# A change to a kernel

A Trainium2 kernel in raw Bass. Each change is traced through the code before it is run; then its result is given, and at the end why.

## The inputs

From the reference program:

~~~python
D_MODEL = 2048
BATCH = 1
SEQ = 128
DEPTH = 2
DEC_BATCH = 1
DEC_SEQ = 128
PAST_LEN = 128
GRID_W = 64
HEAD_DIM = 128
H_A = 6
H_B = 6
KV_B = 2
REP_B = H_B // KV_B
G_C = 4
C_GROUP = 128
W_A = H_A * HEAD_DIM
W_B = H_B * HEAD_DIM
W_C = G_C * C_GROUP
MIX_WIDTH = W_A + W_B + W_C
NA_ROWS = 8
NA_COLS = 16
WIN = 128
BLK = 128
CHUNK = 128
D_FF = -(-8 * D_MODEL // (3 * 256)) * 256
N_MOD = 6
ROPE_BASE = 10000.0
NORM_EPS = 1e-6
ATTN_SCALE = HEAD_DIM ** -0.5
Q_A = 0
K_A = Q_A + W_A
V_A = K_A + W_A
Q_B = V_A + W_A
K_B = Q_B + W_B
V_B = K_B + KV_B * HEAD_DIM
U_C = V_B + KV_B * HEAD_DIM
V_C = U_C + W_C
IN_WIDTH = V_C + W_C
kernel_name = 'hybrid_prefix_diffusion_step'
_drawn_inputs = setup_inputs
def setup_inputs(seed: int = 0) -> dict:
    key = jax.random.key(seed)
    ks = jax.random.split(key, 26)
    def nrm(k, shape, s):
        return jax.random.normal(k, shape, jnp.float32) * s
    D = D_MODEL
    return {
        'x_prompt': nrm(ks[0], (BATCH, SEQ, D), 1.0),
        'x_sample': nrm(ks[1], (DEC_BATCH, DEC_SEQ, D), 1.0),
        'cache_a_k': nrm(ks[2], (DEC_BATCH, DEPTH, H_A, PAST_LEN, HEAD_DIM), 1.0),
        'cache_a_v': nrm(ks[3], (DEC_BATCH, DEPTH, H_A, PAST_LEN, HEAD_DIM), 1.0),
        'cache_b_k': nrm(ks[4], (DEC_BATCH, DEPTH, KV_B, PAST_LEN, HEAD_DIM), 1.0),
        'cache_b_v': nrm(ks[5], (DEC_BATCH, DEPTH, KV_B, PAST_LEN, HEAD_DIM), 1.0),
        'c': nrm(ks[6], (DEC_BATCH, D), 1.0),
        'c_ctx': nrm(ks[7], (D,), 1.0),
        'mod_w': nrm(ks[8], (DEPTH, D, N_MOD * D), 0.5 * D ** -0.5),
        'mod_b': nrm(ks[9], (DEPTH, N_MOD * D), 0.02),
        'norm_mix_pre': 1.0 + nrm(ks[10], (DEPTH, D), 0.05),
        'norm_mix_post': 1.0 + nrm(ks[11], (DEPTH, D), 0.05),
        'norm_ffn_pre': 1.0 + nrm(ks[12], (DEPTH, D), 0.05),
        'norm_ffn_post': 1.0 + nrm(ks[13], (DEPTH, D), 0.05),
        'w_in': nrm(ks[14], (DEPTH, D, IN_WIDTH), D ** -0.5),
        'w_out': nrm(ks[15], (DEPTH, MIX_WIDTH, D), MIX_WIDTH ** -0.5),
        'rpb_a': nrm(ks[16], (DEPTH, H_A, 2 * NA_ROWS - 1, 2 * NA_COLS - 1), 0.3),
        'sink_b': nrm(ks[17], (DEPTH, KV_B, REP_B), 1.0),
        'gmlp_ln_g': 1.0 + nrm(ks[18], (DEPTH, W_C), 0.05),
        'gmlp_ln_b': nrm(ks[19], (DEPTH, W_C), 0.02),
        'gmlp_w': nrm(ks[20], (DEPTH, G_C, CHUNK, CHUNK), CHUNK ** -0.5),
        'gmlp_b': 1.0 + nrm(ks[21], (DEPTH, G_C, CHUNK), 0.1),
        'w_gate': nrm(ks[22], (DEPTH, D, D_FF), D ** -0.5),
        'w_up': nrm(ks[23], (DEPTH, D, D_FF), D ** -0.5),
        'w_down': nrm(ks[24], (DEPTH, D_FF, D), D_FF ** -0.5),
    }
def setup_inputs(seed=0):
    import zlib
    import numpy as np
    out = dict(_drawn_inputs(seed))
    spreads = {}
    factors = {'norm_mix_post': 2.707,
     'norm_ffn_post': 2.92,
     'rpb_a': 5.05,
     'sink_b': 8.0,
     'gmlp_ln_g': 4.256,
     'gmlp_ln_b': 8.0,
     'cache_b_k': 2.89}
    for name, (base, spread) in spreads.items():
        noise = np.random.default_rng([zlib.crc32(name.encode()), seed]).standard_normal(out[name].shape)
        drawn = base * np.exp(spread * noise) if base else spread * noise
        out[name] = __import__('jax').numpy.asarray(drawn.astype(out[name].dtype))
    for name, factor in factors.items():
        out[name] = (out[name] * factor).astype(out[name].dtype)
    return out
~~~

## The kernel

This version passes the check below. Parts that the changes do not touch are left out, as marked.

~~~python
from contextlib import ExitStack
import numpy as np
import concourse.bass as bass
from concourse import mybir
F32 = mybir.dt.float32
F32R = mybir.dt.float32r
ALU = mybir.AluOpType
ACT = mybir.ActivationFunctionType
AX_X = mybir.AxisListType.X
P = 128
D = 2048
KD = D // P
DEPTH = 2
CH = 512
ND = D // CH
NH = 6
KVB = 2
GC = 4
W_IN = 4608
W_INC = W_IN // CH
Q_A, K_A, V_A, Q_B, K_B, V_B, U_C, V_C = 0, 768, 1536, 2304, 3072, 3328, 3584, 4096
# ... lines 22 to 24 left out
NMODC = 6 * D // CH
# ... lines 26 to 28 left out
GRID = 64
KB = 2
# ... lines 31 to 45 stand in the diff
    s += [("soft", 1), ("value", 1), ("score", 3), ("gate_c", 0), ("gate_c", 1)]
    s += [("mod",)] * (n_mods > 2)
# ... lines 48 to 53 left out
class Plan:
    def __init__(self):
        self.unit, self.mod, self.use = 0, 0, dict.fromkeys(BANKS, 0)
        self.fills, self.fill = dict.fromkeys(BANKS, 0), {}
        self.at = {}
# ... lines 59 to 63 left out
        for l in range(DEPTH):
# ... lines 65 to 88 left out
            if l + 1 < DEPTH:
                self.mark((l, "mod_pre_mix"))
                self.mods(MOD_PRE_MIX)
# ... lines 92 to 98 stand in the diff
        for b in banks:
            self.use[b] += n
# ... lines 101 to 107 left out
    def turn(self):
# ... lines 109 to 116 left out
    def gate(self, l, which):
        self.at[(l, "gate_uses", which)] = [[self.take(f"X{s}") for s in range(2)] for _ in range(ND)]
# ... lines 119 to 125 stand in the diff
            elif step[0] == "score":
                banks = [self.acc() for _ in score_banks(step[1])]
            elif step[0] == "value":
                banks = [self.turn() for _ in range(2 if step[1] < 2 else 3)] + [self.acc() for _ in range(2)]
            elif step[0] == "gate_c":
                banks = [self.acc()]
# ... lines 132 to 135 left out
def build_program(nc, a):
    plan = Plan()
# ... lines 138 to 143 stand in the diff
        def sb(name, shape, dt=F32, at=ctx):
# ... lines 145 to 164 stand in the diff
        gatev = sb("gatev", [P, KD, 2])
        ssq = sb("ssq", [P, 2, ND])
# ... lines 167 to 177 left out
        sil = sb("sil", [P, 2, CH], F32, ffn)
        xtmp = sb("xtmp", [P, 2, 4, P], F32, ffn)
# ... lines 180 to 196 stand in the diff
        msum = sb("msum", [P, 2])
        clear = sb("clear", [P, len(BANKS)])
# ... lines 199 to 205 left out
        PADW = 2 * GRID - 1
        rpb_pad = nc.dram_tensor("rpb_pad", [DEPTH * NH * 3, PADW], F32, kind="Internal").ap()
        rpb_rows = nc.dram_tensor("rpb_rows", [GRID, DEPTH * NH * 3, PADW], F32, kind="Internal").ap()
# ... lines 209 to 214 stand in the diff
        const_loaded = sem("const_loaded")
        x_loaded = sem("x_loaded")
        pad_cleared = sem("pad_cleared")
        pad_filled = sem("pad_filled")
        pad_copied = sem("pad_copied")
        att_loaded = sem("att_loaded")
        vrows_clear = sem("vrows_clear")
        silu_ready = sem("silu_ready")
        cond_ready = sem("cond_ready")
# ... lines 224 to 226 left out
        mrow_ready = sem("mrow_ready")
# ... lines 228 to 238 left out
        rope_ready = sem("rope_ready")
# ... lines 240 to 244 left out
        vn_ready = sem("vn_ready")
# ... lines 246 to 253 left out
        def mod_t(l, v):
            c = (l * 6 + v) * KD * 2
# ... lines 256 to 263 stand in the diff
        N_ATT = 12
        block = ctx.enter_context(nc.Block())
        @block.sync
        def _(sp):
            def piece(u, ph, src):
                if not (isinstance(u, int) and u * UNIT + ph < RING):
                    sp.wait_ge(lo_ready, u * UNIT + (ph - RING + 1))
                sp.dma_start(raw[:, ph % RING], src.rearrange("(t p) n -> p t n", p=P)).then_inc(
                    raw_landed[ph % RING], 16)
# ... lines 273 to 310 stand in the diff
                            chunk(i + u, a["w_down"][l], c0 * CH, i * CH)
                    else:
                        for i in range(ND):
                            chunk(u, a["w_down"][l], c0 * CH, i * CH, 2 * n, 2 * n * i)
# ... lines 315 to 321 stand in the diff
        def _(pool):
            own = [0]
            def link(ins):
                own[0] += 1
                ins.then_inc(pool_own, 1)
                pool.wait_ge(pool_own, own[0])
            def load(dst, src, s):
                pool.dma_start(dst, src).then_inc(s, 16)
# ... lines 330 to 354 left out
            for l in range(DEPTH):
# ... lines 356 to 359 left out
                load(ck[:, NH:, :], a["cache_b_k"][0, l].rearrange("h k d -> k h d"), att_loaded)
# ... lines 361 to 368 stand in the diff
                        first = (l * NH * 3 + kr - qr + 1) * PADW + GRID - 1
                        src = bass.AP(rpb_rows.tensor, first,
                                      [[DEPTH * NH * 3 * PADW - 1, GRID], [3 * PADW, NH], [1, GRID]])
                        load(bias[qr * GRID:(qr + 1) * GRID, :, kr * GRID:(kr + 1) * GRID], src, att_loaded)
                _, _, use = plan.at[(l, "win")]
                for b in ("A0", "A1"):
# ... lines 375 to 381 stand in the diff
                for i in range(2):
                    for j in range(2):
                        ins = pool.tensor_tensor(c5[:, j::2, i, :], z5[:, j::2, 1 - i, :],
                                                 sn[:, j:j + 1, i, :].broadcast_to([P, 8, 32]), ALU.mult)
# ... lines 386 to 392 stand in the diff
                for s in range(2):
# ... lines 394 to 401 left out
        def _(pe):
            def free(b, i):
# ... lines 404 to 410 stand in the diff
                    pe.wait_ge(lo_ready, u * UNIT + (ph + j + 1))
                    slot = (ph + j) % RING
                    for kb in range(KB):
                        k = j * KB + kb
                        if ready:
                            ready(k)
                        for s in range(2):
                            t = slice(s * P, (s + 1) * P)
                            for n, (xs, ws_) in enumerate([(lo, whi), (hi, wlo), (hi, whi)]):
# ... lines 420 to 434 stand in the diff
                for t in range(4):
                    mm = pe.matmul(bank["T"][:, 2 * t:2 * t + 2], mrow[:, t * P:(t + 1) * P], rsel[:],
                                   start=True, stop=True)
                mm.then_inc(filled["T"], 1)
            def turn(b, i, tiles, skip_free=False):
                free(b, i)
                for n, t in enumerate(tiles):
                    mm = pe.transpose(bank[b][:, n * P:(n + 1) * P], t, ident[:])
# ... lines 443 to 448 left out
            def xt_ready_at(l, which):
                def ready(k):
                    if k % 4 == 0:
                        pe.wait_ge(xt_ready, xt_count(l, which) - 8 + 2 * (k // 4 + 1))
                return ready
            def gates(l, which):
                pe.wait_ge(gate_ready, 2 * l + which + 1)
                for n, uses in enumerate(plan.at[(l, "gate_uses", which)]):
                    for s, (bk, i) in enumerate(uses):
# ... lines 458 to 467 stand in the diff
                        if s == 1 and b == 3:
                            pe.wait_ge(rope_ready, l + 1)
# ... lines 470 to 514 left out
                    elif kind == "gate_c":
# ... lines 516 to 520 left out
                        for g in range(GC):
                            mm = pe.matmul(bank[b][:, g * P:(g + 1) * P], wst[:, g, :],
# ... lines 523 to 532 left out
            for t in range(4):
# ... lines 534 to 549 stand in the diff
                got = attention(l)
                gates(l, 0)
                u, _, use = plan.at[(l, "out")]
# ... lines 553 to 556 left out
                with pe.Fori(0, ND // 2) as i:
                    dense(i * 2 + u, "A", i + use["A0"], xt_hi, xt_lo)
# ... lines 559 to 587 stand in the diff
                    if g == 1:
# ... lines 589 to 593 left out
                    u, _, use2 = plan.at[(l, "down", g)]
# ... lines 595 to 598 left out
                    else:
                        for i in range(ND):
                            p = "AB"[i % 2]
                            dense(u, p, use2[p + "0"] + i // 2, ht_hi, ht_lo, nk=4 * n, ph=2 * n * i, ready=hidden_ready)
# ... lines 603 to 613 stand in the diff
        def _(act):
            n_sq = [0]
            n_hi = [0]
            def split(u, ph):
                if past_end(u, ph):
                    return
                act.wait_ge(raw_landed[ph % RING], u * (16 * UNIT // RING) + 16 * (ph // RING + 1))
                if not (isinstance(u, int) and u * UNIT + ph < RING):
                    act.wait_ge(w_used, u * UNIT + (ph - RING + 1))
                act.copy(whi[:, ph % RING], raw[:, ph % RING]).then_inc(hi_ready, 1)
            def fill_of(b, i):
                act.wait_ge(filled[b], plan.fill.get((b, i), i + 1) if isinstance(i, int) else i + 1)
            def square(src, dst):
# ... lines 627 to 629 left out
                act.activation(junk[:], src, ACT.Square, accum_out=dst).then_inc(sq_ready, 1)
# ... lines 631 to 644 stand in the diff
                    act.wait_ge(x_loaded, 32)
# ... lines 646 to 671 left out
            def attention(l):
                for s in range(2):
                    if s == 0:
                        _, _, use = plan.at[(l, "win")]
# ... lines 676 to 685 stand in the diff
                        j = step[-1] if kind != "turn_ws" else 0
                        if b == "X0":
                            fill_of(b, i)
                            act.copy(dst[:, 4 * j:4 * j + 4, :], four(bank[b][:])).then_inc(freed[b], 1)
# ... lines 690 to 718 left out
                    elif kind == "turn_c":
                        s = step[1]
                        b, i = banks[0]
                        fill_of(b, i)
# ... lines 723 to 743 stand in the diff
                for i in range(ND):
                    ahead(split, u + i)
                    act.wait_ge(w_used, (u + i + 1) * UNIT)
                    for s in range(2):
                        b = f"{'AB'[i % 2]}{s}"
                        act.copy(f[:, s, i * CH:(i + 1) * CH], bank[b][:]).then_inc(freed[b], 1)
                    for s in range(2):
                        b = f"{'AB'[i % 2]}{s}"
                        act.wait_ge(freed[b], use[b] + i // 2 + 2)
# ... lines 753 to 763 stand in the diff
                            act.wait_ge(freed["B1"], i + (use["B1"] + 1))
                        for s in range(2):
                            act.activation(sil[:, s, :], bank[f"A{s}"][:], ACT.Silu).then_inc(freed[f"A{s}"], 1)
                    def hidden_high(i):
                        for s in range(2):
                            act.wait_ge(filled[f"X{s}"], i + (use[f"X{s}"] + 1))
                            act.wait_ge(x_loaded, 32)
                            act.copy(ht_hi[:, bass.ds(i * 4, 4), s * P:(s + 1) * P],
                                     four(bank[f"X{s}"][:])).then_inc(ht_hi_ready, 1)
# ... lines 773 to 787 stand in the diff
                    u, _, use2 = plan.at[(l, "down", g)]
                    for i in range(ND):
# ... lines 790 to 795 left out
                        for s in range(2):
# ... lines 797 to 799 left out
                            elif g == 2:
                                act.wait_ge(freed[b], use2[b] + i // 2 + 2)
                                square(f[:, s, i * CH:(i + 1) * CH], ssq[:, s, i:i + 1])
# ... lines 803 to 809 stand in the diff
            n_hi = [0]
            def link(ins):
                own[0] += 1
                ins.then_inc(dve_own, 1)
                dve.wait_ge(dve_own, own[0])
            def split(u, ph):
                if past_end(u, ph):
                    return
                dve.wait_ge(hi_ready, u * UNIT + (ph + 1))
                if not (isinstance(u, int) and u * UNIT + ph < RING):
                    dve.wait_ge(w_used, u * UNIT + (ph - RING + 1))
                dve.tensor_tensor(wlo[:, ph % RING], raw[:, ph % RING], whi[:, ph % RING].bitcast(F32),
# ... lines 822 to 830 stand in the diff
            def mean_square(sums, j):
# ... lines 832 to 875 left out
            def post(l, which):
# ... lines 877 to 880 left out
                for n in range(ND):
                    c = slice(n * CH, (n + 1) * CH)
                    for s in range(2):
                        ins = dve.scalar_tensor_tensor(out=f[:, s, c], in0=f[:, s, c], scalar=rstd[:, s:s + 1],
                                                       in1=gate[:, s, c], op0=ALU.mult, op1=ALU.mult)
                    link(ins)
                    for s in range(2):
                        dve.tensor_tensor(x[:, s, c], x[:, s, c], f[:, s, c], ALU.add).then_inc(x_new, 1)
            def attention(l):
# ... lines 890 to 899 stand in the diff
                        j = step[-1] if kind != "turn_ws" else 0
# ... lines 901 to 903 left out
                    elif kind == "score":
# ... lines 905 to 907 left out
                        for (b, i), heads in zip(banks, score_banks(n)):
                            fill_of(b, i)
                            k = len(heads)
                            sc = bank[b][:, 0:k * w].rearrange("p (h w) -> p h w", w=w)
# ... lines 912 to 954 left out
                    elif kind == "norm_v":
# ... lines 956 to 960 left out
                        dve.tensor_scalar(vmv[:, s, 1:2], vmv[:, s, 1:2], EPS, None, ALU.add).then_inc(vmv_ready, 1)
# ... lines 962 to 968 stand in the diff
                        fill_of(b, i)
                        for g in range(GC):
                            ug = z[:, s, U_C + g * P:U_C + (g + 1) * P]
                            c = 3 * P + 2 * KD + l * GC + g
                            ins = dve.scalar_tensor_tensor(out=ug, in0=bank[b][:, g * P:(g + 1) * P],
                                                           scalar=vcols[:, c:c + 1], in1=ug, op0=ALU.add, op1=ALU.mult)
                        ins.then_inc(freed[b], 1)
                    elif kind == "turn_c":
                        s = step[1]
# ... lines 978 to 1007 stand in the diff
                    mod_cols(i + m)
# ... lines 1009 to 1011 left out
                u, _, use = plan.at[(l, "out")]
                for i in range(ND):
                    ahead(split, u + i)
# ... lines 1015 to 1025 stand in the diff
                        for s in range(2):
                            dve.wait_ge(freed[f"A{s}"], i + (use[f"A{s}"] + 2))
                            dve.tensor_tensor(hid[:, s, :], sil[:, s, :], bank[f"B{s}"][:],
                                              ALU.mult).then_inc(freed[f"B{s}"], 1)
                    def hidden_low(i, first):
                        for s in range(2):
                            dve.wait_ge(ht_hi_ready, i * 2 + (first + s + 1))
                            t = (slice(None), bass.ds(i * 4, 4), slice(s * P, (s + 1) * P))
                            dve.tensor_tensor(ht_lo[t], four(bank[f"X{s}"][:]), ht_hi[t].bitcast(F32),
                                              ALU.subtract).then_inc(freed[f"X{s}"], 1)
# ... lines 1036 to 1053 stand in the diff
                    if g == 0:
                        gate_vector(l, 1)
                    if g == 1:
                        gates(l, 1)
                    u, _, use2 = plan.at[(l, "down", g)]
                    for i in range(ND):
# ... lines 1060 to 1065 left out
                        for s in range(2):
                            b = f"{'AB'[i % 2]}{s}"
                            if g:
                                c = slice(i * CH, (i + 1) * CH)
                                dve.tensor_tensor(f[:, s, c], f[:, s, c], bank[b][:], ALU.add).then_inc(freed[b], 1)
                post(l, 1)
# ... lines 1072 to 1078 stand in the diff
_OUTS = [(1, 128, 2048), (1, 128, 2048), (1, 2, 6, 128, 128), (1, 2, 6, 128, 128), (1, 2, 2, 128, 128), (1, 2, 2, 128, 128)]
def constants():
# ... lines 1081 to 1084 left out
    for axis, pos in enumerate((t // GRID, t % GRID)):
        ang = pos.astype(np.float32)[:, None] * freqs[None, :]
        rope[:, 0, axis, 0] = rope[:, 0, axis, 1] = np.cos(ang)
        rope[:, 1, axis, 0] = -np.sin(ang)
        rope[:, 1, axis, 1] = np.sin(ang)
# ... lines 1090 to 1097 stand in the diff
        "c_zero": np.zeros((DEPTH * NH * 3, 2 * GRID - 1), np.float32),
    }
# ... lines 1100 to 1113 left out
~~~

## The check

Each version is built for the chip and then run in the instruction-level simulator with its race detector on. The run must end, and the outputs must be finite and agree with the reference within bounds. A version can fail by a data race, a semaphore race, a deadlock, NaN or inf, wrong values, a read of memory that it has not written, or a refusal by the build. The simulator fills memory that was never written with NaN and refuses most reads of bytes that still belong to an earlier tile.

## Change 1, to the kernel above

~~~diff
--- before.py
+++ after.py
@@ -31,15 +31,17 @@
 UNIT = KD // KB
 RING = 4
 LEAD = 4
+IN_ONE = {1: range(0, 4), 5: range(4, 8)}
+IN_FIRST, IN_SECOND = {3: range(0, 4)}, {3: range(4, 8)}
 MOD_INIT = 8
-MOD_ATT = [4, 1]
-MOD_PRE_FFN = [3, 0]
+MOD_ATT = [3, 2]
+MOD_PRE_FFN = [4, 0]
 MOD_FFN = [True, False]
-MOD_PRE_MIX = 3
+MOD_PRE_MIX = 2
 BANKS = ["A0", "A1", "B0", "B1", "M", "X0", "X1", "T"]
 def attention_steps(n_mods):
-    s = [("turn", 0, b) for b in range(5)] + [("score", 0)] + [("turn_ws",)] + [("score", 1)]
-    s += [("turn_ck", b) for b in range(2)] + [("mod",)] * (n_mods > 0)
+    s = [("turn", 0, b) for b in range(5)] + [("score", 0), ("turn_ws",), ("turn_ck", 0), ("turn_ck", 1)]
+    s += [("score", 1)] + [("mod",)] * (n_mods > 0)
     s += [("norm_v", 0), ("norm_v", 1)]
     s += [("turn", 1, b) for b in range(5)] + [("soft", 0), ("value", 0), ("score", 2)]
     s += [("mod",)] * (n_mods > 1)
@@ -92,7 +94,6 @@
     def mark(self, key):
         self.at[key] = (self.unit, self.mod, dict(self.use))
     def mods(self, n):
-        self.unit += n
         self.mod += n
         self.takes(["M", "T"], n)
     def takes(self, banks, n):
@@ -119,7 +120,7 @@
     def attention(self, l):
         uses = []
         for step in attention_steps(MOD_ATT[l]):
-            mine = (self.unit, self.mod)
+            mine = self.mod
             banks = []
             if step[0] in ("turn", "turn_ck", "turn_ws", "turn_c"):
                 banks = [self.turn()]
@@ -138,6 +139,8 @@
     TOTAL = plan.unit * UNIT
     xin = [a["x_prompt"][0], a["x_sample"][0]]
     xout = [a["out_0"][0], a["out_1"][0]]
+    def four(ap):
+        return ap.rearrange("p (t c) -> p t c", t=4)
     with ExitStack() as ctx:
         def sem(name):
             return ctx.enter_context(nc.semaphore(name))
@@ -145,20 +148,20 @@
             return at.enter_context(nc.sbuf_tensor(name, shape, dt))
         bank = {b: ctx.enter_context(nc.psum_tensor(f"bank_{b}", [P, CH], F32)) for b in BANKS}
         raw = sb("raw", [P, RING, KB, CH])
+        mraw = sb("mraw", [P, RING, KB, CH])
         whi = sb("whi", [P, RING, KB, CH], F32R)
         wlo = sb("wlo", [P, RING, KB, CH], F32R)
         x = sb("x", [P, 2, D])
         xt_hi = sb("xt_hi", [P, KD, 2 * P], F32R)
         xt_lo = sb("xt_lo", [P, KD, 2 * P], F32R)
         ident = sb("ident", [P, P])
-        rsel = sb("rsel", [4, 2])
+        rsel = sb("rsel", [P, 2])
         rope = sb("rope", [P, 2, P])
         edge = sb("edge", [P, P])
-        vrows = sb("vrows", [P, 4, P])
         vcols = sb("vcols", [P, 4 * P])
         silu_c = sb("silu_c", [P, 2, KD])
-        cond = sb("cond", [P, KD * 4 + P], F32R)
-        mrow = sb("mrow", [4, CH])
+        cond = sb("cond", [P, KD * 2 + 32])
+        mrow = sb("mrow", [P, CH])
         modt = sb("modt", [P, DEPTH * NMODC * 8])
         shift = sb("shift", [P, KD, 2])
         scal = sb("scal", [P, KD, 2])
@@ -180,17 +183,17 @@
         ffn.close()
         z = sb("z", [P, 2, W_IN])
         qkt = sb("qkt", [P, 20, P])
-        ck = sb("ck", [P, NH + KVB, P])
         cv = sb("cv", [P, NH + KVB, P])
         ckt = sb("ckt", [P, NH + KVB, P])
         bias = sb("bias", [P, NH, P])
         turned_b = sb("turned_b", [P, 8, P])
-        crossed = sb("crossed", [P, 8, P])
         prob = sb("prob", [P, 2, NH, 2 * P])
         pt = sb("pt", [P, 12, P])
         ln_g = sb("ln_g", [P, CH])
-        ln_b = sb("ln_b", [P, CH])
-        ws = sb("ws", [P, GC, P])
+        vrows = four(z[:, 0, 0:4 * P])
+        late = prob[:, 1].rearrange("p h c -> p (h c)").rearrange("p (t c) -> p t c", c=P)
+        ck, ws = late[:, 0:8, :], late[:, 8:12, :]
+        crossed, ln_b = pt[:, 0:8, :], pt[:, 8:12, :].rearrange("p t c -> p (t c)")
         wst = sb("wst", [P, GC, P])
         sink = sb("sink", [P, NH])
         nsink = sb("nsink", [P, NH])
@@ -209,6 +212,8 @@
         filled = {b: sem(f"filled_{b}") for b in BANKS}
         freed = {b: sem(f"freed_{b}") for b in BANKS}
         raw_landed = [sem(f"raw_landed_{i}") for i in range(RING)]
+        mraw_landed = [sem(f"mraw_landed_{i}") for i in range(RING)]
+        mod_used = sem("mod_used")
         hi_ready = sem("hi_ready")
         lo_ready = sem("lo_ready")
         w_used = sem("w_used")
@@ -256,8 +261,6 @@
             return modt[:, c:c + KD * 2].rearrange("p (t c) -> p t c", c=2)
         def mod_done(l, v):
             return l * NMODC + (v + 1) * ND
-        def four(ap):
-            return ap.rearrange("p (t c) -> p t c", t=4)
         def xt_count(l, which):
             return 16 * l + 8 * (which + 1)
         N_CONST = 13
@@ -273,38 +276,47 @@
             def chunk(u, w, row0, col, pieces=UNIT, ph=0):
                 for j in range(pieces):
                     piece(u, ph + j, w[row0 + j * KB * P:row0 + (j + 1) * KB * P, bass.ds(col, CH)])
-            def mod_chunk(u, m, l):
-                chunk(u, a["mod_w"][l], 0, (m - l * NMODC) * CH)
-            u, m, _ = plan.at[("init",)]
-            mod_chunk(u, m, 0)
+            def mod_chunk(m, l, js=range(UNIT)):
+                for j in js:
+                    if not (isinstance(m, int) and m * UNIT + j < RING):
+                        sp.wait_ge(mod_used, m * UNIT + (j - RING + 1))
+                    src = a["mod_w"][l, j * KB * P:(j + 1) * KB * P, bass.ds((m - l * NMODC) * CH, CH)]
+                    sp.dma_start(mraw[:, j % RING], src.rearrange("(t p) n -> p t n", p=P)).then_inc(
+                        mraw_landed[j % RING], 16)
+            def both(u, w, col, m, l, behind):
+                for j in range(UNIT):
+                    piece(u, j, w[j * KB * P:(j + 1) * KB * P, bass.ds(col, CH)])
+                    if j in behind:
+                        mod_chunk(m, l, behind[j])
+            _, m, _ = plan.at[("init",)]
+            mod_chunk(m, 0)
             with sp.Fori(1, MOD_INIT) as i:
-                mod_chunk(i + u, i + m, 0)
+                mod_chunk(i + m, 0)
             for l in range(DEPTH):
                 u, m, _ = plan.at[(l, "win")]
-                with sp.Fori(0, W_INC) as i:
-                    mod_chunk(i * 2 + u, i + m, l)
-                    chunk(i * 2 + (u + 1), a["w_in"][l], 0, i * CH)
-                for step, _, (u, m) in plan.at[(l, "attention")]:
+                both(u, a["w_in"][l], 0, m, l, IN_ONE)
+                with sp.Fori(1, W_INC) as i:
+                    both(i + u, a["w_in"][l], i * CH, i + m, l, IN_ONE)
+                for step, _, m in plan.at[(l, "attention")]:
                     if step[0] == "mod":
-                        mod_chunk(u, m, l)
+                        mod_chunk(m, l)
                 u, _, _ = plan.at[(l, "out")]
                 with sp.Fori(0, ND) as i:
                     chunk(i + u, a["w_out"][l], 0, i * CH)
                 u, m, _ = plan.at[(l, "mod_pre_ffn")]
                 for i in range(MOD_PRE_FFN[l]):
-                    mod_chunk(u + i, m + i, l)
+                    mod_chunk(m + i, l)
                 for g, (c0, n) in enumerate(GROUPS):
                     u, m, _ = plan.at[(l, "up", g)]
-                    k = 3 if MOD_FFN[l] else 2
                     chunk(u, a["w_gate"][l], 0, c0 * CH)
                     with sp.Fori(0, n - 1) as i:
-                        chunk(i * k + (u + 1), a["w_up"][l], 0, i * CH + c0 * CH)
-                        chunk(i * k + (u + 2), a["w_gate"][l], 0, i * CH + (c0 + 1) * CH)
                         if MOD_FFN[l]:
-                            mod_chunk(i * k + (u + 3), i + m, l + 1)
-                    chunk(u + (n - 1) * k + 1, a["w_up"][l], 0, (c0 + n - 1) * CH)
-                    if MOD_FFN[l]:
-                        mod_chunk(u + n * k - 1, m + n - 1, l + 1)
+                            both(i * 2 + (u + 1), a["w_up"][l], i * CH + c0 * CH, i + m, l + 1, IN_FIRST)
+                            both(i * 2 + (u + 2), a["w_gate"][l], i * CH + (c0 + 1) * CH, i + m, l + 1, IN_SECOND)
+                        else:
+                            chunk(i * 2 + (u + 1), a["w_up"][l], 0, i * CH + c0 * CH)
+                            chunk(i * 2 + (u + 2), a["w_gate"][l], 0, i * CH + (c0 + 1) * CH)
+                    both(u + 2 * n - 1, a["w_up"][l], (c0 + n - 1) * CH, m + n - 1, l + 1, IN_ONE if MOD_FFN[l] else {})
                     u, _, _ = plan.at[(l, "down", g)]
                     if n == 4:
                         with sp.Fori(0, ND) as i:
@@ -315,7 +327,7 @@
                 if l + 1 < DEPTH:
                     u, m, _ = plan.at[(l, "mod_pre_mix")]
                     for i in range(MOD_PRE_MIX):
-                        mod_chunk(u + i, m + i, l + 1)
+                        mod_chunk(m + i, l + 1)
             sp.wait_ge(kv_stored, 16 * 4 * DEPTH)
             sp.wait_ge(x_stored, 32)
         @block.gpsimd
@@ -361,8 +373,8 @@
                 load(cv[:, 0:NH, :], a["cache_a_v"][0, l].rearrange("h k d -> k h d"), att_loaded)
                 load(cv[:, NH:, :], a["cache_b_v"][0, l].rearrange("h k d -> k h d"), att_loaded)
                 load(ln_g[:], a["gmlp_ln_g"][l:l + 1, :].broadcast_to([P, CH]), att_loaded)
-                load(ln_b[:], a["gmlp_ln_b"][l:l + 1, :].broadcast_to([P, CH]), att_loaded)
-                load(ws[:], a["gmlp_w"][l].rearrange("g p q -> p g q"), att_loaded)
+                load(ln_b, a["gmlp_ln_b"][l:l + 1, :].broadcast_to([P, CH]), att_loaded)
+                load(ws, a["gmlp_w"][l].rearrange("g p q -> p g q"), att_loaded)
                 load(sink[:], a["sink_b"][l:l + 1].rearrange("l g r -> l (g r)").broadcast_to([P, NH]), att_loaded)
                 for qr in range(2):
                     for kr in range(2):
@@ -375,7 +387,7 @@
                     pool.wait_ge(freed[b], use[b] + W_INC + 1)
                 zb = z[:, 1, Q_B:V_B].rearrange("p (h c) -> p h c", c=P)
                 z5 = z[:, 1, Q_B:V_B].rearrange("p (h i c) -> p h i c", i=2, c=32)
-                c5 = crossed[:].rearrange("p h c -> p (h c)").rearrange("p (h i c) -> p h i c", i=2, c=32)
+                c5 = crossed.rearrange("p h c -> p (h c)").rearrange("p (h i c) -> p h i c", i=2, c=32)
                 sn = rope[:, 1, :].rearrange("p (j i c) -> p j i c", j=2, i=2)
                 pool.wait_ge(const_loaded, 16 * N_CONST)
                 pool.tensor_tensor(turned_b[:], zb, rope[:, 0:1, :].broadcast_to([P, 8, P]), ALU.mult).then_inc(pool_own, 1)
@@ -386,7 +398,7 @@
                         ins.then_inc(pool_own, 1)
                 own[0] += 5
                 pool.wait_ge(pool_own, own[0])
-                pool.tensor_tensor(turned_b[:], turned_b[:], crossed[:], ALU.add).then_inc(rope_ready, 1)
+                pool.tensor_tensor(turned_b[:], turned_b[:], crossed, ALU.add).then_inc(rope_ready, 1)
                 for dst, col, n in ((a["out_2"], K_A, NH), (a["out_3"], V_A, NH), (a["out_4"], K_B, KVB), (a["out_5"], V_B, KVB)):
                     pool.dma_start(dst[0, l].rearrange("h t d -> t h d"),
                                    z[:, 0, col:col + n * P].rearrange("p (h c) -> p h c", c=P)).then_inc(kv_stored, 16)
@@ -404,7 +416,7 @@
                 pe.wait_ge(freed[b], i + 1)
             def read(b, i):
                 pe.wait_ge(freed[b], i + 2)
-            def dense(u, pair, i, hi, lo, nk=KD, ph=0, ready=None):
+            def dense(u, pair, i, hi, lo, nk=KD, ph=0, ready=None, m=None, behind={}):
                 free(pair + "0", i)
                 free(pair + "1", i)
                 for j in range(nk // KB):
@@ -420,15 +432,17 @@
                                 mm = pe.matmul(bank[f"{pair}{s}"][:], xs[:, k, t], ws_[:, slot, kb, :],
                                                start=(k == 0 and n == 0), stop=(k == nk - 1 and n == 2))
                     mm.then_inc(w_used, 1)
-            def mod(u):
-                for j in range(UNIT):
-                    pe.wait_ge(lo_ready, u * UNIT + (j + 1))
+                    if j in behind:
+                        mod(m, behind[j])
+            def mod(m, js=range(UNIT)):
+                for j in js:
+                    pe.wait_ge(mraw_landed[j % RING], m * (16 * UNIT // RING) + 16 * (j // RING + 1))
                     for kb in range(KB):
                         k = j * KB + kb
-                        st = cond[:, 4 * k:4 * k + P]
-                        pe.matmul(bank["M"][:], st, wlo[:, j % RING, kb, :], start=(k == 0), stop=False)
-                        mm = pe.matmul(bank["M"][:], st, whi[:, j % RING, kb, :], start=False, stop=(k == KD - 1))
-                    mm.then_inc(w_used, 1)
+                        g = 32 * (k % 4)
+                        mm = pe.matmul(bank["M"][g:g + 32, :], cond[:, 2 * k:2 * k + 32], mraw[:, j % RING, kb, :],
+                                       start=(k < 4), stop=(k >= KD - 4))
+                    mm.then_inc(mod_used, 1)
             def mod_tail(i):
                 pe.wait_ge(mrow_ready, i + 1)
                 free("T", i)
@@ -458,10 +472,10 @@
                         turn(bk, i, [gatev[:, 4 * n + t, s:s + 1].broadcast_to([P, P]) for t in range(4)])
             def attention(l):
                 got = {}
-                for step, banks, (u, m) in plan.at[(l, "attention")]:
+                for step, banks, m in plan.at[(l, "attention")]:
                     kind = step[0]
                     if kind == "mod":
-                        mod(u)
+                        mod(m)
                         mod_tail(m)
                     elif kind == "turn":
                         s, b = step[1:]
@@ -534,16 +548,15 @@
                 mm = pe.transpose(bank["X0"][:, t * P:(t + 1) * P], vrows[:, t, :], ident[:])
             mm.then_inc(filled["X0"], 1)
             pe.wait_ge(cond_ready, 1)
-            u, m, _ = plan.at[("init",)]
+            _, m, _ = plan.at[("init",)]
             with pe.Fori(0, MOD_INIT) as i:
-                mod(i + u)
+                mod(i + m)
                 mod_tail(i + m)
             for l in range(DEPTH):
                 pre(l, 0)
                 u, m, use = plan.at[(l, "win")]
                 with pe.Fori(0, W_INC) as i:
-                    mod(i * 2 + u)
-                    dense(i * 2 + (u + 1), "A", i + use["A0"], xt_hi, xt_lo, ready=xt_ready_at(l, 0))
+                    dense(i + u, "A", i + use["A0"], xt_hi, xt_lo, ready=xt_ready_at(l, 0), m=i + m, behind=IN_ONE)
                     mod_tail(i + m)
                 for b in ("A0", "A1"):
                     read(b, use[b] + W_INC - 1)
@@ -559,29 +572,25 @@
                     dense(i * 2 + (u + 1), "B", i + use["B0"], xt_hi, xt_lo)
                 u, m, _ = plan.at[(l, "mod_pre_ffn")]
                 for i in range(MOD_PRE_FFN[l]):
-                    mod(u + i)
+                    mod(m + i)
                     mod_tail(m + i)
                 pre(l, 1)
                 for g, (c0, n) in enumerate(GROUPS):
                     u, m, use = plan.at[(l, "up", g)]
-                    k = 3 if MOD_FFN[l] else 2
                     xr = xt_ready_at(l, 1)
                     def turn_hidden(i):
                         for s in range(2):
                             read(f"B{s}", i + use[f"B{s}"])
                             turn(f"X{s}", i + use[f"X{s}"], [hid[:, s, t * P:(t + 1) * P] for t in range(4)])
                     dense(u, "A", use["A0"], xt_hi, xt_lo, ready=xr)
+                    first, second, one = (IN_FIRST, IN_SECOND, IN_ONE) if MOD_FFN[l] else ({}, {}, {})
                     with pe.Fori(0, n - 1) as i:
-                        dense(i * k + (u + 1), "B", i + use["B0"], xt_hi, xt_lo)
-                        dense(i * k + (u + 2), "A", i + (use["A0"] + 1), xt_hi, xt_lo)
-                        if MOD_FFN[l]:
-                            mod(i * k + (u + 3))
+                        dense(i * 2 + (u + 1), "B", i + use["B0"], xt_hi, xt_lo, m=i + m, behind=first)
+                        dense(i * 2 + (u + 2), "A", i + (use["A0"] + 1), xt_hi, xt_lo, m=i + m, behind=second)
                         turn_hidden(i)
                         if MOD_FFN[l]:
                             mod_tail(i + m)
-                    dense(u + (n - 1) * k + 1, "B", use["B0"] + n - 1, xt_hi, xt_lo)
-                    if MOD_FFN[l]:
-                        mod(u + n * k - 1)
+                    dense(u + 2 * n - 1, "B", use["B0"] + n - 1, xt_hi, xt_lo, m=m + n - 1, behind=one)
                     turn_hidden(n - 1)
                     if MOD_FFN[l]:
                         mod_tail(m + n - 1)
@@ -603,11 +612,13 @@
                 if l + 1 < DEPTH:
                     u, m, _ = plan.at[(l, "mod_pre_mix")]
                     for i in range(MOD_PRE_MIX):
-                        mod(u + i)
+                        mod(m + i)
                         mod_tail(m + i)
-        def ahead(split, u, ph=0, pieces=UNIT):
+        def ahead(split, u, ph=0, pieces=UNIT, between=None):
             for j in range(pieces):
                 split(u, ph + LEAD + j)
+                if between and j == pieces - 2:
+                    between()
         def past_end(u, ph):
             return isinstance(u, int) and u * UNIT + ph >= TOTAL
         @block.scalar
@@ -631,14 +642,11 @@
             def high(dst, src):
                 n_hi[0] += 1
                 act.copy(dst, src).then_inc(hi_x, 1)
-            def mod_row(u, i):
-                act.wait_ge(w_used, u * UNIT + UNIT)
+            def mod_row(i):
+                act.wait_ge(mod_used, i * UNIT + UNIT)
                 if not (isinstance(i, int) and i == 0):
                     act.wait_ge(filled["T"], i)
-                act.copy(mrow[:], bank["M"][0:4, :]).then_inc(mrow_ready, 1)
-            def mod(u, i):
-                ahead(split, u)
-                mod_row(u, i)
+                act.copy(mrow[:], bank["M"][:]).then_inc(mrow_ready, 1)
             def pre(l, which):
                 j = 4 * l + 2 * which + 1
                 if which == 0 and l == 0:
@@ -676,10 +684,10 @@
                         for b in ("A0", "A1"):
                             act.wait_ge(freed[b], use[b] + W_INC + 1)
                     act.activation(z[:, s, U_C:W_IN], z[:, s, U_C:W_IN], ACT.Gelu_apprx_tanh).then_inc(gelu_ready, 1)
-                for step, banks, (u, m) in plan.at[(l, "attention")]:
+                for step, banks, m in plan.at[(l, "attention")]:
                     kind = step[0]
                     if kind == "mod":
-                        mod(u, m)
+                        mod_row(m)
                     elif kind in ("turn", "turn_ck", "turn_ws"):
                         b, i = banks[0]
                         dst = {"turn": qkt, "turn_ck": ckt, "turn_ws": wst}[kind]
@@ -723,21 +731,20 @@
                         high(xt_hi[:, 12:16, s * P:(s + 1) * P], four(bank[b][:]))
             def exp_last(n):
                 act.activation(esink[:, n, 0:1], nmax[:, n, 0:1], ACT.Copy).then_inc(exp_ready, 1)
-            for j in range(LEAD):
-                split(0, j)
             act.wait_ge(freed["X0"], 2)
             act.activation(silu_c[:].rearrange("p c t -> p (c t)"), vcols[:, 3 * P:3 * P + 2 * KD],
                            ACT.Silu).then_inc(silu_ready, 1)
-            u, m, _ = plan.at[("init",)]
-            mod(u, m)
+            _, m, _ = plan.at[("init",)]
+            mod_row(m)
             with act.Fori(1, MOD_INIT) as i:
-                mod(i + u, i + m)
+                mod_row(i + m)
+            for j in range(LEAD):
+                split(0, j)
             for l in range(DEPTH):
                 pre(l, 0)
                 u, m, _ = plan.at[(l, "win")]
                 with act.Fori(0, W_INC) as i:
-                    mod(i * 2 + u, i + m)
-                    ahead(split, i * 2 + (u + 1))
+                    ahead(split, i + u, between=lambda: mod_row(i + m))
                 attention(l)
                 gates(l, 0)
                 u, _, use = plan.at[(l, "out")]
@@ -753,11 +760,10 @@
                         square(f[:, s, i * CH:(i + 1) * CH], ssq[:, s, i:i + 1])
                 u, m, _ = plan.at[(l, "mod_pre_ffn")]
                 for i in range(MOD_PRE_FFN[l]):
-                    mod(u + i, m + i)
+                    mod_row(m + i)
                 pre(l, 1)
                 for g, (c0, n) in enumerate(GROUPS):
                     u, m, use = plan.at[(l, "up", g)]
-                    k = 3 if MOD_FFN[l] else 2
                     def silu(u, i, first=False):
                         act.wait_ge(w_used, u * UNIT + UNIT)
                         if not (first and g == 0 and l == 0):
@@ -773,15 +779,11 @@
                     ahead(split, u)
                     silu(u, 0, True)
                     with act.Fori(0, n - 1) as i:
-                        ahead(split, i * k + (u + 1))
-                        ahead(split, i * k + (u + 2))
-                        silu(i * k + (u + 2), i + 1)
-                        if MOD_FFN[l]:
-                            mod(i * k + (u + 3), i + m)
+                        ahead(split, i * 2 + (u + 1))
+                        ahead(split, i * 2 + (u + 2), between=(lambda: mod_row(i + m)) if MOD_FFN[l] else None)
+                        silu(i * 2 + (u + 2), i + 1)
                         hidden_high(i)
-                    ahead(split, u + (n - 1) * k + 1)
-                    if MOD_FFN[l]:
-                        mod(u + n * k - 1, m + n - 1)
+                    ahead(split, u + 2 * n - 1, between=(lambda: mod_row(m + n - 1)) if MOD_FFN[l] else None)
                     hidden_high(n - 1)
                     if g == 1:
                         gates(l, 1)
@@ -803,7 +805,7 @@
                 if l + 1 < DEPTH:
                     u, m, _ = plan.at[(l, "mod_pre_mix")]
                     for i in range(MOD_PRE_MIX):
-                        mod(u + i, m + i)
+                        mod_row(m + i)
         @block.vector
         def _(dve):
             own = [0]
@@ -822,9 +824,6 @@
                                   ALU.subtract).then_inc(lo_ready, 1)
             def fill_of(b, i):
                 dve.wait_ge(filled[b], plan.fill.get((b, i), i + 1) if isinstance(i, int) else i + 1)
-            def mod(u, i):
-                ahead(split, u)
-                mod_cols(i)
             def mod_cols(i):
                 dve.wait_ge(filled["T"], i + 1)
                 dve.tensor_scalar(modt[:, bass.ds(i * 8, 8)], bank["T"][:, 0:8], 1.0, None, ALU.mult).then_inc(freed["T"], 1)
@@ -890,10 +889,10 @@
                 dve.wait_ge(att_loaded, 16 * N_ATT * (l + 1))
                 dve.tensor_tensor(bias[:], bias[:], edge[:].unsqueeze(1).broadcast_to([P, NH, P]), ALU.add)
                 link(dve.tensor_scalar(nsink[:], sink[:], -1.0, None, ALU.mult))
-                for step, banks, (u, m) in plan.at[(l, "attention")]:
+                for step, banks, m in plan.at[(l, "attention")]:
                     kind = step[0]
                     if kind == "mod":
-                        mod(u, m)
+                        mod_cols(m)
                     elif kind in ("turn", "turn_ck", "turn_ws"):
                         b, i = banks[0]
                         dst = {"turn": qkt, "turn_ck": ckt, "turn_ws": wst}[kind]
@@ -962,7 +961,7 @@
                         dve.wait_ge(vrstd_ready, 2 * l + s + 1)
                         link(dve.tensor_scalar(v, v, vmv[:, s, 0:1], vrstd[:, s:s + 1], ALU.subtract, ALU.mult))
                         link(dve.tensor_tensor(v, v, ln_g[:], ALU.mult))
-                        dve.tensor_tensor(v, v, ln_b[:], ALU.add).then_inc(vn_ready, 1)
+                        dve.tensor_tensor(v, v, ln_b, ALU.add).then_inc(vn_ready, 1)
                     elif kind == "gate_c":
                         s = step[1]
                         b, i = banks[0]
@@ -978,30 +977,27 @@
                         b, i = banks[0]
                         t = (slice(None), slice(12, 16), slice(s * P, (s + 1) * P))
                         low(xt_lo[t], four(bank[b][:]), xt_hi[t], freed[b])
-            dve.memset(vrows[:], 0.0).then_inc(vrows_clear, 1)
+            dve.memset(vrows, 0.0).then_inc(vrows_clear, 1)
             dve.memset(minus_half[:], -0.5)
-            dve.memset(cond[:].bitcast(F32), 0.0)
+            dve.memset(cond[:, 2 * KD:], 0.0)
             for b in BANKS:
                 dve.memset(clear[:, BANKS.index(b):BANKS.index(b) + 1], 0.0).then_inc(freed[b], 1)
             fill_of("X0", 0)
             dve.tensor_copy(vcols[:], bank["X0"][:]).then_inc(freed["X0"], 1)
             dve.wait_ge(silu_ready, 1)
-            ct = cond[:, 0:4 * KD].rearrange("p (t j) -> p t j", j=4)
-            sc = silu_c[:].rearrange("p c t -> p t c")
-            link(dve.tensor_copy(ct[:, :, 0:2], sc))
-            dve.tensor_tensor(ct[:, :, 2:4], sc, ct[:, :, 0:2].bitcast(F32), ALU.subtract).then_inc(cond_ready, 1)
+            dve.tensor_copy(cond[:, 0:2 * KD].rearrange("p (t c) -> p t c", c=2),
+                            silu_c[:].rearrange("p c t -> p t c")).then_inc(cond_ready, 1)
+            u, m, _ = plan.at[("init",)]
+            with dve.Fori(0, MOD_INIT) as i:
+                mod_cols(i + m)
             for j in range(LEAD):
                 split(0, j)
-            u, m, _ = plan.at[("init",)]
-            with dve.Fori(0, MOD_INIT) as i:
-                mod(i + u, i + m)
             for l in range(DEPTH):
                 pre(l, 0)
                 u, m, use = plan.at[(l, "win")]
                 with dve.Fori(0, W_INC) as i:
-                    ahead(split, i * 2 + u)
-                    ahead(split, i * 2 + (u + 1))
-                    dve.wait_ge(w_used, i * (2 * UNIT) + (u + 2) * UNIT)
+                    ahead(split, i + u)
+                    dve.wait_ge(w_used, i * UNIT + (u + 1) * UNIT)
                     for s in range(2):
                         dve.tensor_scalar(z[:, s, bass.ds(i * CH, CH)], bank[f"A{s}"][:], 1.0, None,
                                           ALU.mult).then_inc(freed[f"A{s}"], 1)
@@ -1015,11 +1011,10 @@
                 post(l, 0)
                 u, m, _ = plan.at[(l, "mod_pre_ffn")]
                 for i in range(MOD_PRE_FFN[l]):
-                    mod(u + i, m + i)
+                    mod_cols(m + i)
                 pre(l, 1)
                 for g, (c0, n) in enumerate(GROUPS):
                     u, m, use = plan.at[(l, "up", g)]
-                    k = 3 if MOD_FFN[l] else 2
                     def multiply(u, i):
                         dve.wait_ge(w_used, u * UNIT + UNIT)
                         dve.wait_ge(filled["X1"], i + use["X1"])
@@ -1036,18 +1031,14 @@
                     first = 2 * (FFC * l + c0)
                     ahead(split, u)
                     with dve.Fori(0, n - 1) as i:
-                        ahead(split, i * k + (u + 1))
-                        multiply(i * k + (u + 1), i)
-                        ahead(split, i * k + (u + 2))
-                        if MOD_FFN[l]:
-                            ahead(split, i * k + (u + 3))
+                        ahead(split, i * 2 + (u + 1))
+                        multiply(i * 2 + (u + 1), i)
+                        ahead(split, i * 2 + (u + 2))
                         hidden_low(i, first)
                         if MOD_FFN[l]:
                             mod_cols(i + m)
-                    ahead(split, u + (n - 1) * k + 1)
-                    multiply(u + (n - 1) * k + 1, n - 1)
-                    if MOD_FFN[l]:
-                        ahead(split, u + n * k - 1)
+                    ahead(split, u + 2 * n - 1)
+                    multiply(u + 2 * n - 1, n - 1)
                     hidden_low(n - 1, first)
                     if MOD_FFN[l]:
                         mod_cols(m + n - 1)
@@ -1072,7 +1063,7 @@
                 if l + 1 < DEPTH:
                     u, m, _ = plan.at[(l, "mod_pre_mix")]
                     for i in range(MOD_PRE_MIX):
-                        mod(u + i, m + i)
+                        mod_cols(m + i)
 _INS = ['x_prompt', 'x_sample', 'cache_a_k', 'cache_a_v', 'cache_b_k', 'cache_b_v', 'c', 'c_ctx', 'mod_w', 'mod_b',
         'norm_mix_pre', 'norm_mix_post', 'norm_ffn_pre', 'norm_ffn_post', 'w_in', 'w_out', 'rpb_a', 'sink_b',
         'gmlp_ln_g', 'gmlp_ln_b', 'gmlp_w', 'gmlp_b', 'w_gate', 'w_up', 'w_down']
@@ -1090,8 +1081,8 @@
     col = t % GRID
     c0 = np.clip(col - 8, 0, GRID - 16)
     ok = (col[None, :] >= c0[:, None]) & (col[None, :] < c0[:, None] + 16)
-    rsel = np.zeros((4, 2), np.float32)
-    rsel[[0, 2], 0] = rsel[[1, 3], 1] = 1
+    rsel = np.zeros((P, 2), np.float32)
+    rsel[0::32, 0] = rsel[1::32, 1] = 1
     return {
         "c_ident": np.eye(P, dtype=np.float32), "c_rsel": rsel, "c_rope": rope.reshape(P, 2 * P),
         "c_edge": np.where(ok, 0, NEG).astype(np.float32),
~~~

### Trace

1. The diff, in order.
- Constants: IN_ONE, IN_FIRST and IN_SECOND are new. MOD_ATT becomes [3, 2], MOD_PRE_FFN [4, 0], MOD_PRE_MIX 2. Attention steps are reordered.
- Plan: `mods` no longer advances `self.unit`, and attention records only `self.mod`.
- Buffers: `mraw` (four slots) is new. rsel, cond and mrow change shape. vrows moves into z, ck and ws into prob[:, 1], crossed and ln_b into pt.
- Semaphores: mraw_landed[0..3] and mod_used are new.
- sync: mod weights go into mraw, placed behind dense pieces by `both`.
- pool: the aliased names are used.
- PE: `mod` uses fp32 weights and four 32-row groups of bank M, interleaved inside `dense`.
- ACT: `mod_row` replaces `mod` and is called through `between`; the initial splits move after init.
- DVE: `mod_cols` replaces `mod`; the initial splits move; memsets and cond change.
- constants: rsel is [P, 2].

2. Chunk counts. Layer 0: 8 init + 9 in win + 3 in attention + 4 before the FFN = 24 = NMODC. D_FF = 5632 gives 11 columns of 512, so 24 + 11 + 2 = 37. Layer 1: 37 + 9 + 2 + 0 = 48. The totals match 2 * 24, and `pre(1, 0)` needs 24 + 8 = 32, already present. This closes.

3. New matmul form. `cond[:, 2 * k:2 * k + 32]` at k = 15 covers columns 30 to 61 of 64. Columns 0 to 31 come from the tensor_copy of silu_c and 32 to 63 from the memset, so every column has a writer. Output starts are g = 0, 32, 64, 96. Could `start=(k < 4)` in one quadrant erase another's partial sum? The Trainium skill's PSUM page states that a first matmul clears the bank only over the quadrants it writes, and k = 0..3 visit four different quadrants. Rows other than 32n and 32n + 1 are finite cross terms, and `rsel[0::32, 0] = rsel[1::32, 1] = 1` multiplies them by zero. Closed.

4. The mraw ring. For m = 0, j = 0..3 issue with no wait. j = 4 waits mod_used >= 1, which PE increments after its piece 0. PE waits mraw_landed[0] >= 16 for j = 0 and 32 for j = 4; at m = 1 the values are 48 and 64. Each slot has at most one load outstanding, since a refill follows the use that waited for the previous load. Bank M is reused only after `mod_tail` has waited for mrow_ready. Closed for init: ACT runs `mod_row` 0..7 and DVE `mod_cols` 0..7 before either begins `split(0, j)`, and SP issues the init chunks before the first w_in piece, so the orders agree.

5. A middle win trip, i = 3, unit 3, m = 11. SP issues pieces 0 and 1, then mod pieces 0..3, whose last wait is mod_used >= 88, the end of chunk 10. PE reached that behind piece 5 of unit 2. Mod pieces 4..7 follow piece 5. On ACT, `ahead` splits ph 4..11: ph 4..7 belong to this unit and ph 8..11 are pieces 0..3 of unit 4. Does ACT block the loop by needing unit 4 before `mod_row(11)`? SP reaches unit 4 piece 2 once mod_used reaches 96, which PE supplies behind piece 5 of unit 3, needing only splits already made. ACT then passes ph 10 and runs `mod_row(11)`, and PE's `mod_tail` proceeds. The middle trip closes.

6. The last win trip, i = 8, layer 0, unit 8, m = 16. ACT's `ahead` again takes ph 4..11 before it leaves the trip, with `mod_row(16)` after ph 10. At ph 8 the wait is `raw_landed[0]` >= 8 * 32 + 48 = 304: the nineteenth load into slot 0, that is piece 0 of unit 9. Units 0 to 8 supply only 18 loads to that slot, 288. Who issues the nineteenth? After win, SP's next piece is in `chunk(i + u, a["w_out"][l], 0, i * CH)`. Before it, in SP's program order, stands `for step, _, m in plan.at[(l, "attention")]` with `mod_chunk(m, l)`, three chunks, m = 17, 18, 19.

7. SP there. m = 17, j = 0..3 wait for mod_used 133 to 136; chunk 16 brings it to 136, so they pass. j = 4 waits mod_used >= 17 * 8 + 1 = 137, which only PE's `mod(17)` can give, inside `attention(0)`. Can PE arrive there? Its last win trip finishes dense unit 8 and chunk 16, then `mod_tail(16)` waits mrow_ready >= 17. The seventeenth mrow_ready increment is ACT's `mod_row(16)`, placed after ph 10, while ACT stands at ph 8.

8. The cycle is therefore: ACT at ph 8 waits for SP's w_out piece 0; SP waits for mod_used 137; PE waits for mrow_ready 17; ACT must supply it. Could the first four mraw slots release SP? No, eight pieces are needed for chunk 17 alone. Could another queue load raw? Only `piece` writes it. `past_end` does not skip ph 8, because the unit is a loop expression, not an int. DVE waits too, for hi_ready beyond what ACT gives. The old plan counted attention's mods as units in the same ring, so the lookahead pieces came in SP's own order; the separate ring took that away.

9. Other places, briefly. The aliases of vrows, ck, ws, crossed and ln_b have their layer 0 accesses before or around attention; the pool waits guarding reloads for layer 1 are in left-out lines, and layer 1 is not reached. Space: mraw adds 16 KiB a partition. vrows, ck, crossed, ws and ln_b give back 14 KiB, 12 of it in the attention phase; the FFN-phase total cannot be formed from the printed lines.

10. Weighing: the cycle in steps 6 to 8 depends on no timing and is met at the end of layer 0's w_in loop. The space growth and layer 1 aliases stay possible but unproven. The forecast is a hang.

Verdict before the run: it deadlocks (chance of passing: 4 in 100).

### Result

The version deadlocked.

~~~text
DeadlockException: Deadlock detected!
simulate(): machine quiescent with 5 timeline(s) still parked — deadlock:
  Core 0: SP waits for PE, PE waits for ACT, ACT waits for SP.
  The program has branches, so an instruction said to be still to come may never run.
  Core 0: SP is stuck at I-309 (DMACopy, kernel.py:284): mod_used (Sem124) is 136 and must be >= 137. PE I-2757 (Matmult, kernel.py:443) adds 1 on each pass of its loop, and PE is stuck in that loop at I-2877; 151 more instructions would add to it.
  Core 0: PE is stuck at I-2877 (EventSemaphore, just before kernel.py:450): mrow_ready (Sem140) is 16 and must be >= 17. ACT I-9983 (TensorCopy, kernel.py:649) adds 1 on each pass of its loop, and ACT is stuck in that loop at I-9962; 18 more instructions would add to it.
  Core 0: ACT is stuck at I-9962 (RegisterAlu, just before kernel.py:634): raw_landed_0 (Sem116) is 288 and must be >= 304. SP I-364 (DMACopy, kernel.py:274) would add 16, but comes 24 instructions after I-309, where SP is stuck; 75 more instructions would add to it.
  Core 0: DVE is stuck at I-12683 (EventSemaphore, just before kernel.py:823): hi_ready (Sem125) is 72 and must be >= 73. ACT I-9942 (TensorCopy, kernel.py:634) adds 1 on each pass of its loop, and ACT is stuck in that loop at I-9962; 443 more instructions would add to it.
  Core 0: PL is stuck at I-2540 (EventSemaphore, just before kernel.py:393): freed_A0 (Sem108) is 9 and must be >= 10. ACT I-10017 (Activation, kernel.py:707) would add 1, but comes 34 instructions after I-9962, where ACT is stuck; 39 more instructions would add to it.
~~~

## Trying a fix

Steps 6 to 8 found it: ACT's raw_landed_0 288 under 304, SP's mod_used 136 under 137 and PE's mrow_ready 16 under 17 close the cycle. Issuing the next unit's LEAD pieces before SP's mod-only chunks breaks it; MOD_PRE_FFN and MOD_PRE_MIX carry the same slip.

~~~diff
--- before.py
+++ after.py
@@ -284,7 +284,8 @@
                     sp.dma_start(mraw[:, j % RING], src.rearrange("(t p) n -> p t n", p=P)).then_inc(
                         mraw_landed[j % RING], 16)
-            def both(u, w, col, m, l, behind):
+            def both(u, w, col, m, l, behind, start=0):
                 for j in range(UNIT):
-                    piece(u, j, w[j * KB * P:(j + 1) * KB * P, bass.ds(col, CH)])
+                    if j >= start:
+                        piece(u, j, w[j * KB * P:(j + 1) * KB * P, bass.ds(col, CH)])
                     if j in behind:
                         mod_chunk(m, l, behind[j])
@@ -295,13 +296,16 @@
             for l in range(DEPTH):
                 u, m, _ = plan.at[(l, "win")]
-                both(u, a["w_in"][l], 0, m, l, IN_ONE)
+                both(u, a["w_in"][l], 0, m, l, IN_ONE, LEAD if l else 0)
                 with sp.Fori(1, W_INC) as i:
                     both(i + u, a["w_in"][l], i * CH, i + m, l, IN_ONE)
+                u, _, _ = plan.at[(l, "out")]
+                chunk(u, a["w_out"][l], 0, 0, LEAD)
                 for step, _, m in plan.at[(l, "attention")]:
                     if step[0] == "mod":
                         mod_chunk(m, l)
-                u, _, _ = plan.at[(l, "out")]
-                with sp.Fori(0, ND) as i:
+                both(u, a["w_out"][l], 0, m, l, {}, LEAD)
+                with sp.Fori(1, ND) as i:
                     chunk(i + u, a["w_out"][l], 0, i * CH)
+                chunk(plan.at[(l, "up", 0)][0], a["w_gate"][l], 0, GROUPS[0][0] * CH, LEAD)
                 u, m, _ = plan.at[(l, "mod_pre_ffn")]
                 for i in range(MOD_PRE_FFN[l]):
@@ -309,5 +313,5 @@
                 for g, (c0, n) in enumerate(GROUPS):
                     u, m, _ = plan.at[(l, "up", g)]
-                    chunk(u, a["w_gate"][l], 0, c0 * CH)
+                    both(u, a["w_gate"][l], c0 * CH, m, l, {}, 0 if g else LEAD)
                     with sp.Fori(0, n - 1) as i:
                         if MOD_FFN[l]:
@@ -327,4 +331,5 @@
                 if l + 1 < DEPTH:
                     u, m, _ = plan.at[(l, "mod_pre_mix")]
+                    chunk(plan.at[(l + 1, "win")][0], a["w_in"][l + 1], 0, 0, LEAD)
                     for i in range(MOD_PRE_MIX):
                         mod_chunk(m + i, l + 1)
~~~

The four early pieces wait only for lo_ready of the preceding unit's pieces 4 to 7, which DVE supplies before it needs the lookahead, so ACT can leave each dense section. Piece order and slot counts stay the same, and no buffer grows. The remaining risk is layer 1: reloads into prob[:, 1] and pt rest on left-out pool waits, and a race there could have been hidden. Passing is more likely than not. Chance of passing: 77 in 100.

The patched version passed the check.

The run confirms that moving the lookahead pieces ahead of the mod chunks ends the deadlock, and that layer 1's reloads raise no fault in the simulator; the patched version was not run on a chip. The patch cures the fault and keeps `mraw`, its interleaving and the aliases. The hunks for `w_gate` and layer 1's `w_in` were not tested alone; for the second, the lookahead in `down` is inferred from left-out lines.

## Why change 1 failed

The deciding rule comes from the code: waits in each queue's program order that form a closed cycle never clear. A chip would hang too; the Trainium skill's hang page lists unsatisfiable semaphore waits as a cause.

The first kernel kept attention's mods as units of the single ring, so the LEAD pieces that `ahead` asks for were SP's next loads, and no chunk stood between them that needed ACT's later work.

The trace in hindsight. Steps 6 to 8 decided the case and hold. A middle trip passes because SP's next dense pieces there wait only on chunks that PE finishes before its `mod_tail`. The trace stopped at the first join. By the code's order, the out-to-up join (chunks 20 to 23) and the layer 0 to layer 1 join (chunks 35 and 36) close the same cycle, though neither was run unpatched; for the second, the lookahead of the `down` loop stands in left-out lines and is inferred. Step 9's open doubts, the space and the layer 1 aliases, rested partly on left-out lines. The patched version keeps `mraw` and the aliases and passes, so in the simulator neither is a fault.

To carry over. When a producer's shared stream is split into two rings, check at each phase boundary that a consumer's fixed lookahead asks only for pieces issued before any wait that depends on that consumer's later work; the middle trips of a loop need not show it.
